# Two-layer modulated trunk: GLA, windowed attention, gated delta network, SwiGLU feed-forward

A Trainium2 kernel in Tile, and a series of changes to it. Each change is traced through the code, then its result is given.

Each of two layers normalises `xs`, projects it with `gemm`, runs `swa`, `gdn` and `gla` into `mix`, adds the gated output projection, and then does the same for a SwiGLU feed-forward. `gemm` streams weights over the sync queue, splits them into high and low `F32R` parts on ScalarE and VectorE, and accumulates three products per contraction block in four `psa` banks, which `evac` reads out. The modulation vectors are computed beside this: `mods` holds small steps that accumulate `w_mod` rows into an `acc` tile, `tick` emits some of them after each `gemm` step, and `need` emits whatever a consumer still lacks. `finish` turns an `acc` tile into shift and scale columns or into a `gate` tile with two 512-column rows, and `closed` keeps `tick` from starting a gate too early. Semaphores are generated from the tile accesses, so what the code has to get right is the order in which tiles of one tag are first written and last read.

## The kernel

This version passes the check below.

~~~python
from collections import deque
from contextlib import ExitStack
import numpy as np
import concourse.bass as bass
import concourse.tile as tile
from concourse import mybir
from concourse._compat import with_exitstack
F32 = mybir.dt.float32
F32R = mybir.dt.float32r
BF16 = mybir.dt.bfloat16
U16 = mybir.dt.uint16
I32 = mybir.dt.int32
AF = mybir.ActivationFunctionType
ALU = mybir.AluOpType
AX = mybir.AxisListType
P = 128
D = 2048
T = 256
NB = T // P
KD = D // P
DEPTH = 2
D_FF = 5632
EPS = 1e-6
ROPE_THETA = 500000.0
LEVELS = (1, 2, 4, 8, 16, 32, 64)
TWO_PI = 2.0 * np.pi
PI_HI = 6.28125
PI_MID = 0.0019350051879882812
PI_LO = float(TWO_PI - 6.28125 - 0.0019350051879882812)
NEG = -1.0e30
K_BLOCKS = (4, 4, 4, 4)
TAIL = 2
FIN_LAG = 4
RATE_IN = (1.3, 0.4)
RATE_A = (0.5, 0.4)
RATE_OUT = (2.0, 0.4)
RATE_FFN = (0.61, 0.25)
AQ, AV, AG, BQ, BK, CQ, CK, CV, CZ = 0, 512, 1024, 1552, 2576, 2832, 3344, 3856, 4368
def _constants():
    i = np.arange(P)
    row, col = i[:, None], i[None, :]
    freq = (ROPE_THETA ** (-np.arange(8) / 8.0)).astype(np.float32)
    parts = {
        "ident": row == col,
        "upper": col >= row,
        "lower": row > col,
        "freq": np.tile(freq[None], (P, 1)),
    }
    for m in LEVELS:
        sib = ((row // m) ^ 1) == (col // m)
        parts[f"up{m}"] = sib & (col > row)
        if m > 1:
            parts[f"lo{m}"] = sib & (row > col)
    keys = np.arange(2 * P)[None, :]
    dist = row + P - keys
    parts["band"] = np.where((dist >= 0) & (dist < P), 0.0, NEG)
    parts = {n: a.astype(np.float32) for n, a in parts.items()}
    where, at = {}, 0
    for n, a in parts.items():
        where[n] = (at, a.shape[1])
        at += a.shape[1]
    return where, np.ascontiguousarray(np.concatenate(list(parts.values()), 1))
CONST_AT, CONSTS = _constants()
N_FULL = 3 * P + 8
SMALL = {}
_at = 0
for _n, _w in (("conv", 48), ("gla_gain", 1), ("gdn_gain", 1), ("b_gk", 256), ("sinks", 16),
               ("a_log", 4), ("dt", 4)):
    SMALL[_n] = (_at, _w)
    _at += _w
SMALL_W = _at
@with_exitstack
def trunk(ctx: ExitStack, tc, x, cT, pos, small, consts, b_mod, w_mod, w_in, w_gk, w_out,
          w_gate, w_up, w_down, final_gain, out):
    nc = tc.nc
    kp = ctx.enter_context(tc.tile_pool(name="kp", bufs=1))
    rawp = ctx.enter_context(tc.tile_pool(name="rawp", bufs=3))
    modp = ctx.enter_context(tc.tile_pool(name="modp", bufs=2))
    wsp = ctx.enter_context(tc.tile_pool(name="wsp", bufs=3))
    accp = ctx.enter_context(tc.tile_pool(name="accp", bufs=2))
    gatep = ctx.enter_context(tc.tile_pool(name="gatep", bufs=2))
    hmp = ctx.enter_context(tc.tile_pool(name="hmp", bufs=28))
    smp = ctx.enter_context(tc.tile_pool(name="smp", bufs=2))
    psa = ctx.enter_context(tc.tile_pool(name="psa", bufs=4, space=bass.MemoryType.PSUM))
    psm = ctx.enter_context(tc.tile_pool(name="psm", bufs=3, space=bass.MemoryType.PSUM))
    psf = ctx.enter_context(tc.tile_pool(name="psf", bufs=1, space=bass.MemoryType.PSUM))
    uid = [0]
    def nm(s):
        uid[0] += 1
        return f"{s}_{uid[0]}"
    def tl(pool, shape, tag, dt=F32, bufs=None):
        return pool.tile(shape, dt, tag=tag, name=nm(tag), bufs=bufs)
    def bank(tag="mm"):
        return tl(psm, [P, 512], tag)
    V, A, G, TE, SY = nc.vector, nc.scalar, nc.gpsimd, nc.tensor, nc.sync
    def bc(ap, n, axis):
        ap = ap.unsqueeze(axis)
        shape = list(ap.shape)
        shape[axis] = n
        return ap.to_broadcast(shape)
    ct = tl(kp, [P, N_FULL], "consts")
    SY.dma_start(ct, consts[:, :N_FULL])
    n_mask = CONSTS.shape[1] - N_FULL
    masks = tl(kp, [P, n_mask], "masks", BF16)
    with tc.tile_pool(name="setup", bufs=1, reuse_waits="tile") as pool:
        m32 = tl(pool, [P, n_mask], "m32")
        SY.dma_start(m32, consts[:, N_FULL:])
        V.tensor_copy(masks, m32)
    c_raw = tl(kp, [P, KD], "c_raw")
    SY.dma_start(c_raw, cT)
    xs = tl(kp, [P, NB, D], "xs")
    def cst(name):
        o, w = CONST_AT[name]
        return ct[:, o:o + w] if o < N_FULL else masks[:, o - N_FULL:o - N_FULL + w]
    ident = cst("ident")
    ones = tl(kp, [P, P], "ones")
    G.memset(ones, 1.0)
    ones_r = tl(kp, [P, P], "ones_r", F32R)
    A.activation(ones_r, ones, AF.Copy)
    eps_t = tl(kp, [P, 1], "eps")
    G.memset(eps_t, EPS)
    c_act = tl(kp, [P, KD], "c_act")
    A.activation(c_act, c_raw, AF.Silu)
    pos_i = tl(kp, [P, NB], "pos_i", I32)
    SY.dma_start(pos_i, pos)
    pos_f = tl(kp, [P, NB], "pos_f")
    V.tensor_copy(pos_f, pos_i)
    ang = tl(kp, [P, NB, 8], "ang")
    V.tensor_tensor(ang, bc(pos_f, 8, 2), bc(cst("freq"), NB, 1), ALU.mult)
    trig = {}
    for name, turn in (("sin", 0.0), ("cos", 0.25)):
        n = tl(kp, [P, NB, 8], "turns" + name)
        V.tensor_scalar(n, ang, float(1.0 / TWO_PI), turn, ALU.mult, ALU.add)
        V.tensor_scalar(n, n, 12582912.0, -12582912.0, ALU.add, ALU.add)
        r = tl(kp, [P, NB, 8], "trig" + name)
        V.scalar_tensor_tensor(r, n, -PI_HI, ang, ALU.mult, ALU.add)
        V.scalar_tensor_tensor(r, n, -PI_MID, r, ALU.mult, ALU.add)
        V.scalar_tensor_tensor(r, n, -PI_LO, r, ALU.mult, ALU.add)
        V.tensor_scalar(r, r, float(TWO_PI * turn), 3.1415925, ALU.add, ALU.min)
        V.tensor_scalar(r, r, -3.1415925, None, ALU.max)
        A.activation(r, r, AF.Sin)
        trig[name] = r
    SY.dma_start(xs, x.rearrange("(b p) d -> p b d", p=P))
    mod_col, gate_row = {}, {}
    SHIFT1, SCALE1, GATE1, SHIFT2, SCALE2, GATE2 = range(6)
    def mod_segment(l, part, k0, nk):
        width = nk * P
        rows = 1024 // width
        st = {}
        def step(i):
            c0 = part * D + k0 * P
            if i == 0:
                st["acc"] = tl(accp, [P, 1024], "acc")
                G.memset(st["acc"][:, :width], 0.0)
                SY.dma_start(st["acc"][0:1, :width], b_mod[l:l + 1, c0:c0 + width])
            acc = st["acc"][:, :width]
            n = min(rows, KD - i)
            raw = tl(modp, [P, 1024], "mraw")[:, :n * width].rearrange("p (a n) -> p a n", a=n)
            SY.dma_start(raw, w_mod[l, i * P:(i + n) * P, c0:c0 + width]
                         .rearrange("(a p) n -> p a n", p=P))
            for a in range(n):
                V.scalar_tensor_tensor(acc, raw[:, a], c_act[:, i + a:i + a + 1], acc,
                                       ALU.mult, ALU.add)
            if i + n == KD:
                fins.append([FIN_LAG, lambda: finish(acc)])
        def finish(acc):
            if part in (GATE1, GATE2):
                g = tl(gatep, [P, 1024], "gate")
                for j in range(width // 512):
                    src = acc[:, j * 512:(j + 1) * 512]
                    t = tl(modp, [P, 2, 512], "mraw", F32R)
                    A.activation(t[:, 0], src, AF.Copy)
                    V.tensor_tensor(t[:, 1], src, t[:, 0].bitcast(F32), ALU.subtract)
                    ps = tl(psf, [P, 512], "fin")
                    for i in range(2):
                        TE.matmul(ps, ones_r, t[:, i], start=i == 0, stop=i == 1)
                    A.activation(g[:, j * 512:(j + 1) * 512], ps, AF.Copy)
                    gate_row[l, part, k0 // 4 + j] = g[:, j * 512:(j + 1) * 512]
                return
            ps = tl(psf, [P, 512], "fin")
            for j in range(nk):
                TE.matmul(ps[:, j:j + 1], acc[:, j * P:(j + 1) * P], ones[:, 0:1],
                          start=True, stop=True)
            t = tl(smp, [P, nk], f"mod{part}_{k0 if l == 0 and part < 2 else k0 // 8}_{nk}")
            if part in (SHIFT1, SHIFT2):
                V.tensor_copy(t, ps[:, :nk])
            else:
                o = (0 if part == SCALE1 else KD) + k0
                V.scalar_tensor_tensor(t, ps[:, :nk], 1.0, gains[:, l, o:o + nk],
                                       ALU.add, ALU.mult)
            for j in range(nk):
                mod_col[l, part, k0 + j] = t[:, j:j + 1]
        return [((l, part), lambda i=i: step(i)) for i in range(0, KD, rows)]
    mods, fins = deque(), deque()
    closed = {(l, p) for l in range(DEPTH) for p in (GATE1, GATE2)} - {(0, GATE1)}
    rate = [0.0, 0.0]
    def tick(weight=1.0):
        rate[0] += rate[1] * weight
        while rate[0] >= 1.0:
            rate[0] -= 1.0
            if mods and mods[0][0] not in closed:
                mods.popleft()[1]()
        for f in fins:
            f[0] -= weight
        while fins and fins[0][0] <= 0:
            fins.popleft()[1]()
    def need(table, key):
        while key not in table:
            if fins:
                fins.popleft()[1]()
            else:
                mods.popleft()[1]()
        return table[key]
    def gemm(segs, ks, lhs, evac, tail=0):
        width = sum(s[2] for s in segs)
        offs = [sum(s[2] for s in segs[:j]) for j in range(len(segs))]
        runs = []
        for (w, c, n), o in zip(segs, offs):
            if runs and runs[-1][0] is w and runs[-1][1] + runs[-1][2] == c:
                runs[-1][2] += n
            else:
                runs.append([w, c, n, o])
        ps = {}
        late = []
        def products(i, k, blk, wh, wl):
            if i == 0:
                for j in range(len(segs)):
                    ps[blk, j] = tl(psa, [P, 512], "acc")
            xh, xl = lhs(k, blk)
            last = i == len(ks) - 1
            for first, (xa, wa) in enumerate(((xh, wh), (xh, wl), (xl, wh))):
                for j, s in enumerate(segs):
                    TE.matmul(ps[blk, j][:, :s[2]], xa, wa[:, offs[j]:offs[j] + s[2]],
                              start=i == 0 and first == 0, stop=last and first == 2)
            if last:
                for j in range(len(segs)):
                    evac(blk, j, ps[blk, j])
        for i, k in enumerate(ks):
            raw = tl(rawp, [P, 1024], "raw")
            for w, c, n, o in runs:
                SY.dma_start(raw[:, o:o + n], w[k * P:(k + 1) * P, c:c + n])
            wh = tl(wsp, [P, 1024], "wh", F32R)
            wl = tl(wsp, [P, 1024], "wl", F32R)
            A.activation(wh[:, :width], raw[:, :width], AF.Copy)
            V.tensor_tensor(wl[:, :width], raw[:, :width], wh[:, :width].bitcast(F32),
                            ALU.subtract)
            products(i, k, 0, wh, wl)
            if i >= len(ks) - tail:
                late.append((i, k, 1, wh, wl))
            else:
                products(i, k, 1, wh, wl)
            tick(width / 1024)
        for a in late:
            products(*a)
    def split(src, scale=None):
        h = tl(hmp, [P, 4, P], "hm", F32R)
        lo = tl(hmp, [P, 4, P], "hm", F32R)
        h2, lo2 = (t.rearrange("p a b -> p (a b)") for t in (h, lo))
        if scale is None:
            A.activation(h2, src, AF.Copy)
            V.tensor_tensor(lo2, src, h2.bitcast(F32), ALU.subtract)
        else:
            A.activation(h2, src, AF.Copy, scale=scale)
            V.scalar_tensor_tensor(lo2, src, scale, h2.bitcast(F32), ALU.mult, ALU.subtract)
        return h, lo
    def transpose4(src):
        ps = bank()
        for j in range(4):
            TE.transpose(ps[:, j * P:(j + 1) * P], src[:, j * P:(j + 1) * P], ident)
        return ps
    def rsqrt(pool, out, v):
        t = tl(pool, list(v.shape), f"rs{v.shape[-1]}")
        oi = out.bitcast(I32)
        V.tensor_scalar(oi, v.bitcast(I32), 1, None, ALU.logical_shift_right)
        V.tensor_scalar(oi, oi, -1.0, 1597463007.0, ALU.mult, ALU.add)
        V.tensor_scalar(v, v, -0.5, None, ALU.mult)
        for _ in range(3):
            V.tensor_tensor(t, out, out, ALU.mult)
            V.tensor_tensor(t, t, v, ALU.mult)
            V.scalar_tensor_tensor(out, t, 1.5, out, ALU.add, ALU.mult)
    ssq = {}
    def square(blk, j):
        if j == 0:
            ssq[blk] = tl(smp, [P, 4], f"ssp{blk}")
        junk = scr[0]()
        A.activation(junk, xs[:, blk, j * 512:(j + 1) * 512], AF.Square,
                     accum_out=ssq[blk][:, j:j + 1])
    def inv_rms(blk):
        s = tl(smp, [P, 1], f"ss{blk}")
        V.tensor_reduce(s, ssq[blk], AX.X, ALU.add)
        V.tensor_scalar(s, s, 1.0 / D, EPS, ALU.mult, ALU.add)
        r = tl(smp, [P, 1], f"rms{blk}")
        rsqrt(smp, r, s)
        return r
    def norm(l, sub, blk, r, js=range(4)):
        res = {}
        for j in js:
            xn = scr[0]()
            V.tensor_scalar(xn, xs[:, blk, j * 512:(j + 1) * 512], r, None, ALU.mult)
            ps = transpose4(xn)
            h32 = scr[0]()
            for i in range(4):
                k = j * 4 + i
                need(mod_col, (l, 3 * sub + 1, k))
                A.activation(h32[:, i * P:(i + 1) * P], ps[:, i * P:(i + 1) * P], AF.Identity,
                             scale=mod_col[l, 3 * sub + 1, k], bias=mod_col[l, 3 * sub, k])
            res[j] = split(h32)
        return res
    scr = [None]
    small_t, wgk_t = {}, {}
    gains = tl(kp, [P, DEPTH, 2 * KD], "gains")
    SY.dma_start(gains, small[:, :, :2 * KD].rearrange("l p n -> p l n"))
    def load_small(l):
        small_t[l] = tl(kp, [P, SMALL_W], "small")
        SY.dma_start(small_t[l], small[l][:, 2 * KD:])
        wgk_t[l] = tl(kp, [16, 256], "wgk")
        SY.dma_start(wgk_t[l], w_gk[l])
    def sm(l, name):
        o, w = SMALL[name]
        return small_t[l][:, o:o + w]
    k0 = 0
    for n in K_BLOCKS:
        for part in (SHIFT1, SCALE1):
            mods.extend(mod_segment(0, part, k0, n))
        k0 += n
    for l in range(DEPTH):
        for parts in ((GATE1,), (SHIFT2, SCALE2), (GATE2,)) if l == 0 else (
                (SHIFT1, SCALE1), (SHIFT2, SCALE2), (GATE1,), (GATE2,)):
            for k0 in (0, 8):
                for part in parts:
                    mods.extend(mod_segment(l, part, k0, 8))
    mix = {}
    def gated(pool, tag, o_ap, zg, blk, group, gain, scale=None):
        junk = tl(pool, [P, 512], tag)
        s = tl(smp, [P, 4], "gss")
        for h in range(4):
            A.activation(junk[:, :P], o_ap[:, h * P:(h + 1) * P], AF.Square,
                         accum_out=s[:, h:h + 1])
        if scale is not None:
            V.tensor_tensor(s, s, scale, ALU.mult)
            V.tensor_tensor(s, s, scale, ALU.mult)
        V.tensor_scalar(s, s, 1.0 / P, EPS, ALU.mult, ALU.add)
        r = tl(smp, [P, 4], "grs")
        rsqrt(smp, r, s)
        if scale is not None:
            V.tensor_tensor(r, r, scale, ALU.mult)
        g = tl(pool, [P, 512], tag)
        for h in range(4):
            V.scalar_tensor_tensor(g[:, h * P:(h + 1) * P], o_ap[:, h * P:(h + 1) * P],
                                   r[:, h:h + 1], zg[:, h * P:(h + 1) * P],
                                   ALU.mult, ALU.mult)
        mix[blk, group] = split(transpose4(g), gain)
    def h4(ap):
        return ap.rearrange("p (h d) -> p h d", h=4)
    def gdn(l, pool, pc, zg, cbca):
        conv = sm(l, "conv")
        hat = {}
        for gi, name in enumerate("qkv"):
            for c2 in range(2):
                ps = bank()
                p3 = ps.rearrange("p (c t) -> p c t", c=2)
                for c in range(2):
                    for blk in range(NB):
                        TE.transpose(p3[:, c, blk * P:(blk + 1) * P],
                                     pc[gi][blk][:, (2 * c2 + c) * P:(2 * c2 + c + 1) * P],
                                     ident)
                y = tl(pool, [P, 2, T], "g")
                for c in range(2):
                    ch = gi * 4 + c2 * 2 + c
                    A.activation(y[:, c], p3[:, c], AF.Copy, scale=conv[:, ch * 4 + 3:ch * 4 + 4])
                    for i in range(3):
                        d = 3 - i
                        V.scalar_tensor_tensor(y[:, c, d:], p3[:, c, :T - d],
                                               conv[:, ch * 4 + i:ch * 4 + i + 1],
                                               y[:, c, d:], ALU.mult, ALU.add)
                A.activation(y, y, AF.Silu)
                hat[name, c2] = y
        neg_a = tl(smp, [P, 4], "neg_a")
        A.activation(neg_a, sm(l, "a_log"), AF.Exp)
        beta, gg = {}, {}
        for blk in range(NB):
            b = tl(smp, [P, 4], f"beta{blk}")
            A.activation(b, cbca[blk][:, 0:4], AF.Exp, scale=-1.0)
            V.tensor_scalar(b, b, 1.0, None, ALU.add)
            V.reciprocal(b, b)
            beta[blk] = b
            u = tl(smp, [P, 4], f"u{blk}")
            V.tensor_tensor(u, cbca[blk][:, 4:8], sm(l, "dt"), ALU.add)
            e = tl(smp, [P, 4], f"e{blk}")
            V.scalar_tensor_tensor(e, u, -1.0, u, ALU.mult, ALU.min)
            A.activation(e, e, AF.Exp)
            s = tl(smp, [P, 4], f"s{blk}")
            V.tensor_scalar(s, e, 2.0, None, ALU.add)
            V.reciprocal(s, s)
            V.tensor_tensor(s, s, e, ALU.mult)
            s2 = tl(smp, [P, 4], f"sq{blk}")
            V.tensor_tensor(s2, s, s, ALU.mult)
            p = tl(smp, [P, 4], f"p{blk}")
            V.tensor_scalar(p, s2, 2.0 / 17.0, 2.0 / 15.0, ALU.mult, ALU.add)
            for n in (13, 11, 9, 7, 5, 3, 1):
                V.tensor_tensor(p, p, s2, ALU.mult)
                V.tensor_scalar(p, p, 2.0 / n, None, ALU.add)
            V.tensor_tensor(p, p, s, ALU.mult)
            V.scalar_tensor_tensor(p, u, 0.0, p, ALU.max, ALU.add)
            V.scalar_tensor_tensor(p, p, -1.0, neg_a, ALU.mult, ALU.mult)
            gg[blk] = p
        ps = bank()
        for ni, name in enumerate("qk"):
            for c2 in range(2):
                sq = tl(pool, [P, 2, T], "g")
                A.activation(sq, hat[name, c2], AF.Square)
                for c in range(2):
                    for blk in range(NB):
                        n = ni * 8 + blk * 4 + c2 * 2 + c
                        TE.matmul(ps[:, n:n + 1], sq[:, c, blk * P:(blk + 1) * P],
                                  ones[:, 0:1], start=True, stop=True)
        ss = tl(smp, [P, 16], "qkss")
        V.tensor_scalar(ss, ps[:, :16], EPS, None, ALU.add)
        norms = tl(smp, [P, 8], "knorm")
        V.tensor_copy(norms, ss[:, 8:])
        rs = tl(smp, [P, 16], "qkrs")
        rsqrt(smp, rs, ss)
        V.tensor_tensor(norms, norms, rs[:, 8:], ALU.mult)
        q_scale = tl(smp, [P, 8], "qscale")
        V.tensor_scalar(q_scale, rs[:, :8], float(P ** -0.5), None, ALU.mult)
        wt = tl(smp, [P, 8], "wt")
        V.tensor_tensor(wt, rs[:, 8:], rs[:, 8:], ALU.mult)
        for blk in range(NB):
            V.tensor_tensor(wt[:, blk * 4:blk * 4 + 4], wt[:, blk * 4:blk * 4 + 4], beta[blk],
                            ALU.mult)
        v_tok = {}
        for blk in range(NB):
            ps = bank()
            v = tl(pool, [P, 512], "g")
            for h in range(4):
                s = slice(h * P, (h + 1) * P)
                TE.transpose(ps[:, s], hat["v", h // 2][:, h % 2, blk * P:(blk + 1) * P], ident)
                A.activation(v[:, s], ps[:, s], AF.Copy,
                             scale=norms[:, blk * 4 + h:blk * 4 + h + 1])
            v_tok[blk] = v
        def ch(name, h, blk):
            return hat[name, h // 2][:, h % 2, blk * P:(blk + 1) * P]
        LT, Tm, U, attn, k_dec, eg = {}, {}, {}, {}, {}, {}
        for blk in range(NB):
            R = tl(pool, [P, 512], "g")
            for h in range(4):
                V.tensor_scalar(R[:, h * P:(h + 1) * P], cst("upper"), gg[blk][:, h:h + 1],
                                None, ALU.mult)
            ps = bank()
            TE.matmul(ps, cst("lower"), R, start=True, stop=True)
            dec = tl(pool, [P, 512], "g")
            A.activation(dec, ps, AF.Exp)
            for h in range(4):
                V.scalar_tensor_tensor(dec[:, h * P:(h + 1) * P], dec[:, h * P:(h + 1) * P],
                                       wt[:, blk * 4 + h:blk * 4 + h + 1], cst("upper"),
                                       ALU.mult, ALU.mult)
            if blk == 0:
                ps = bank()
                for h in range(4):
                    TE.transpose(ps[:, h * P:(h + 1) * P], ch("k", h, 0), ident)
                kd = tl(pool, [P, 512], "g")
                V.tensor_tensor(h4(kd), h4(ps), h4(dec)[:, :, P - 1:P].to_broadcast([P, 4, P]),
                                ALU.mult)
                k_dec = kd
            else:
                ps = bank()
                TE.matmul(ps[:, :4], cst("upper"), gg[blk], start=True, stop=True)
                eg = tl(smp, [P, 4], "eg")
                A.activation(eg, ps[:, :4], AF.Exp)
                neg_eg = tl(smp, [P, 4], "neg_eg")
                V.tensor_scalar(neg_eg, eg, -1.0, None, ALU.mult)
            ps = bank()
            for h in range(4):
                TE.matmul(ps[:, h * P:(h + 1) * P], ch("k", h, blk), ch("k", h, blk),
                          start=True, stop=True)
            lt = tl(pool, [P, 512], "g")
            V.tensor_tensor(lt, ps, dec, ALU.mult)
            LT[blk] = lt
            ps = bank()
            for h in range(4):
                TE.matmul(ps[:, h * P:(h + 1) * P], ch("k", h, blk), ch("q", h, blk),
                          start=True, stop=True)
            at = tl(pool, [P, 512], "g")
            V.tensor_tensor(at, ps, dec, ALU.mult)
            attn[blk] = at
            u = tl(pool, [P, 512], "g")
            V.tensor_tensor(h4(u), h4(lt), bc(cst("up1"), 4, 1), ALU.mult)
            V.tensor_tensor(h4(u), bc(ident, 4, 1), h4(u), ALU.subtract)
            U[blk] = u
            t = tl(pool, [P, 512], "g")
            A.activation(t, transpose4(u), AF.Copy)
            Tm[blk] = t
        for m in LEVELS[1:]:
            for blk in range(NB):
                ps = bank()
                for h in range(4):
                    s = slice(h * P, (h + 1) * P)
                    TE.matmul(ps[:, s], LT[blk][:, s], Tm[blk][:, s], start=True, stop=True)
                m1 = tl(pool, [P, 512], "g")
                V.tensor_tensor(h4(m1), h4(ps), bc(cst(f"lo{m}"), 4, 1), ALU.mult)
                ps = bank()
                if m < LEVELS[-1]:
                    for h in range(4):
                        s = slice(h * P, (h + 1) * P)
                        TE.matmul(ps[:, s], U[blk][:, s], m1[:, s], start=True, stop=True)
                    V.tensor_tensor(Tm[blk], Tm[blk], ps, ALU.subtract)
                    A.activation(U[blk], transpose4(Tm[blk]), AF.Copy)
                else:
                    for h in range(4):
                        s = slice(h * P, (h + 1) * P)
                        TE.matmul(ps[:, s], m1[:, s], U[blk][:, s], start=True, stop=True)
                    V.tensor_tensor(U[blk], U[blk], ps, ALU.subtract)
        state = None
        for blk in range(NB):
            rhs = v_tok[blk]
            if blk == 1:
                ps = bank()
                for h in range(4):
                    s = slice(h * P, (h + 1) * P)
                    TE.matmul(ps[:, s], ch("k", h, 1), state[:, s], start=True, stop=True)
                for h in range(4):
                    s = slice(h * P, (h + 1) * P)
                    V.scalar_tensor_tensor(rhs[:, s], ps[:, s], neg_eg[:, h:h + 1], rhs[:, s],
                                           ALU.mult, ALU.add)
            ps = bank()
            for h in range(4):
                s = slice(h * P, (h + 1) * P)
                TE.matmul(ps[:, s], U[blk][:, s], rhs[:, s], start=True, stop=True)
            vn = tl(pool, [P, 512], "g")
            A.activation(vn, ps, AF.Copy)
            if blk == 0:
                ps = bank()
                for h in range(4):
                    s = slice(h * P, (h + 1) * P)
                    TE.matmul(ps[:, s], k_dec[:, s], vn[:, s], start=True, stop=True)
                state = tl(pool, [P, 512], "g")
                A.activation(state, ps, AF.Copy)
                ps = bank()
                for h in range(4):
                    s = slice(h * P, (h + 1) * P)
                    TE.matmul(ps[:, s], attn[0][:, s], vn[:, s], start=True, stop=True)
                gated(pool, "g", ps, zg[0], 0, 3, sm(l, "gdn_gain"), q_scale[:, 0:4])
            else:
                ps = bank()
                for h in range(4):
                    s = slice(h * P, (h + 1) * P)
                    TE.matmul(ps[:, s], ch("q", h, 1), state[:, s], start=True, stop=True)
                t = tl(pool, [P, 512], "g")
                V.tensor_tensor(h4(t), h4(ps), bc(eg, P, 2), ALU.mult)
                ps = bank()
                for h in range(4):
                    s = slice(h * P, (h + 1) * P)
                    TE.matmul(ps[:, s], attn[1][:, s], vn[:, s], start=True, stop=True)
                V.tensor_tensor(t, t, ps, ALU.add)
                gated(pool, "g", t, zg[1], 1, 3, sm(l, "gdn_gain"), q_scale[:, 4:8])
    def gla(l, pool, qk_tok, v_tok, zg, lr):
        chan = []
        for i in range(2):
            ps = bank()
            p3 = ps.rearrange("p (g t) -> p g t", g=2)
            for g in range(2):
                for blk in range(NB):
                    TE.transpose(p3[:, g, blk * P:(blk + 1) * P],
                                 qk_tok[blk][:, i * T + g * P:i * T + (g + 1) * P], ident)
            y = tl(pool, [P, 2, T], "a")
            A.activation(y.rearrange("p g t -> p (g t)"), ps, AF.Copy,
                         scale=0.125 if i == 0 else 1.0)
            chan.append(y)
        qT, kT = chan
        ps = bank()
        for blk in range(NB):
            TE.transpose(ps[:16, blk * P:(blk + 1) * P], lr[blk], ident)
        lrT = tl(pool, [16, T], "lrT", bufs=1)
        A.activation(lrT, ps[:16, :T], AF.Copy)
        ps = bank()
        for blk in range(NB):
            TE.matmul(ps[:, blk * T:(blk + 1) * T], lrT[:, blk * P:(blk + 1) * P], wgk_t[l],
                      start=True, stop=True)
        z = tl(pool, [P, NB, T], "a")
        V.tensor_tensor(z, ps.rearrange("p (b c) -> p b c", b=NB), bc(sm(l, "b_gk"), NB, 1),
                        ALU.add)
        az = tl(pool, [P, NB, T], "a")
        V.scalar_tensor_tensor(az, z, -1.0, z, ALU.mult, ALU.min)
        A.preload_act_table_set("natural_log_exp_and_others")
        A.activation(az, az, AF.Exp)
        A.activation(az, az, AF.Ln, bias=1.0)
        V.scalar_tensor_tensor(z, z, 0.0, az, ALU.min, ALU.subtract)
        ps = bank()
        for g in range(2):
            for blk in range(NB):
                TE.matmul(ps[:, g * T + blk * P:g * T + (blk + 1) * P],
                          z[:, blk, g * P:(g + 1) * P], cst("upper"), start=True, stop=True)
        b = tl(pool, [P, 2, T], "a")
        A.activation(b.rearrange("p g t -> p (g t)"), ps, AF.Copy)
        Am = [tl(pool, [P, 2, NB, P], "a") for r in range(2)]
        cross = tl(pool, [P, 2, 2, P], "a")
        def level(m):
            if m == 0:
                lhs_t, rhs_t = kT, qT
            else:
                w = 2 * m
                e = tl(pool, [P, 2, T], "a")
                if m == P:
                    V.tensor_tensor(e[:, :, :P], b[:, :, :P],
                                    b[:, :, P - 1:P].to_broadcast([P, 2, P]), ALU.subtract)
                    V.tensor_copy(e[:, :, P:], b[:, :, P:])
                else:
                    bv = b.rearrange("p g (n w) -> p g n w", w=w)
                    V.tensor_tensor(e.rearrange("p g (n w) -> p g n w", w=w), bv,
                                    bv[:, :, :, m - 1:m].to_broadcast([P, 2, T // w, w]),
                                    ALU.subtract)
                A.activation(e, e, AF.Abs)
                A.activation(e, e, AF.Exp, scale=-1.0 / 16.0)
                y = tl(pool, [P, 2, T], "a")
                for src, lo in ((kT, 0), (qT, m)):
                    def view(t):
                        return t.rearrange("p g (n w) -> p g n w", w=w)[:, :, :, lo:lo + m]
                    V.tensor_tensor(view(y), view(src), view(e), ALU.mult)
                lhs_t = rhs_t = y
            for r in range(2):
                rows = slice(64 * r, 64 * r + 64)
                ps = bank()
                if m == P:
                    p3 = ps[:, :T].rearrange("p (g t) -> p g t", g=2)
                    for g in range(2):
                        TE.matmul(p3[:, g], lhs_t[rows, g, :P], rhs_t[rows, g, P:],
                                  start=True, stop=True)
                    A.activation(cross[:, r], p3, AF.Copy)
                    continue
                p4 = ps.rearrange("p (g b t) -> p g b t", g=2, b=NB)
                for g in range(2):
                    for blk in range(NB):
                        s = slice(blk * P, (blk + 1) * P)
                        TE.matmul(p4[:, g, blk], lhs_t[rows, g, s], rhs_t[rows, g, s],
                                  start=True, stop=True)
                a3 = Am[r].rearrange("p g b t -> p (g b) t")
                p3 = ps.rearrange("p (n t) -> p n t", t=P)
                if m == 0:
                    V.tensor_tensor(a3, p3, bc(ident, 4, 1), ALU.mult)
                else:
                    V.copy_predicated(a3, bc(cst(f"up{m}").bitcast(U16), 4, 1), p3)
        for m in (0,) + LEVELS + (P,):
            level(m)
        for blk in range(NB):
            ps = bank()
            for h in range(4):
                o = ps[:, h * P:(h + 1) * P]
                if blk == 1:
                    TE.matmul(o, cross[:, h % 2, h // 2], v_tok[0][:, h * P:(h + 1) * P],
                              start=True, stop=False)
                TE.matmul(o, Am[h % 2][:, h // 2, blk], v_tok[blk][:, h * P:(h + 1) * P],
                          start=blk == 0, stop=True)
            gated(pool, "a", ps, zg[blk], blk, 0, sm(l, "gla_gain"))
    def rope(pool, ap, blk, heads):
        cos, sin = (bc(trig[n][:, blk], heads, 1) for n in ("cos", "sin"))
        x1, x2 = ap[:, :, 0:8], ap[:, :, 8:16]
        t = [tl(pool, [P, heads, 8], f"rope{i}", bufs=1) for i in range(4)]
        V.tensor_tensor(t[0], x1, cos, ALU.mult)
        V.tensor_tensor(t[1], x2, sin, ALU.mult)
        V.tensor_tensor(t[2], x2, cos, ALU.mult)
        V.tensor_tensor(t[3], x1, sin, ALU.mult)
        V.tensor_tensor(x1, t[0], t[1], ALU.subtract)
        V.tensor_tensor(x2, t[2], t[3], ALU.add)
    def swa_keys(pool, kv):
        ps = bank()
        p3 = ps.rearrange("p (g t) -> p g t", g=2)
        for blk in range(NB):
            kv3 = kv[blk].rearrange("p (h d) -> p h d", h=4)
            rope(pool, kv3[:, 0:2], blk, 2)
            dup = tl(pool, [P, 2, 2, 64], "kdup", bufs=1)
            V.tensor_copy(dup, bc(kv3[:, 0:2], 2, 2))
            for g in range(2):
                TE.transpose(p3[:, g, blk * P:(blk + 1) * P],
                             dup[:, g].rearrange("p r d -> p (r d)"), ident)
        kT = tl(pool, [P, 2, T], "kT", bufs=1)
        A.activation(kT.rearrange("p g t -> p (g t)"), ps, AF.Copy, scale=0.125)
        return kT
    def swa(l, pool, blk, g, q_tok, kT, kv):
        rope(pool, q_tok.rearrange("p (h d) -> p h d", h=8), blk, 8)
        qT = tl(pool, [P, 4, P], "b")
        A.activation(qT.rearrange("p a b -> p (a b)"), transpose4(q_tok), AF.Copy)
        nk = (blk + 1) * P
        per = 512 // nk
        mask = cst("band")[:, 2 * P - nk:]
        o_ps = tl(psm, [P, 512], "mm")
        den = tl(smp, [P, 8], "den")
        pT_of = {}
        for i in range(0, 4, per):
            for r in range(2):
                hs = slice(g * 8 + i * 2 + r, g * 8 + (i + per - 1) * 2 + r + 1, 2)
                loc = slice(i * 2 + r, (i + per - 1) * 2 + r + 1, 2)
                sink = sm(l, "sinks")[:, hs]
                rows = slice(64 * r, 64 * r + 64)
                ps = bank()
                for j in range(per):
                    TE.matmul(ps[:, j * nk:(j + 1) * nk], qT[rows, i + j],
                              kT[rows, g, :nk], start=True, stop=True)
                s = tl(pool, [P, per, nk], "b")
                V.tensor_tensor(s, ps.rearrange("p (j k) -> p j k", j=per),
                                bc(mask, per, 1), ALU.add)
                mx = tl(smp, [P, per], f"mx{blk}", bufs=4)
                V.tensor_reduce(mx, s, AX.X, ALU.max)
                V.tensor_tensor(mx, mx, sink, ALU.max)
                neg = tl(smp, [P, per], f"neg{blk}", bufs=4)
                V.tensor_scalar(neg, mx, -1.0, None, ALU.mult)
                tot = tl(smp, [P, per], f"tot{blk}", bufs=4)
                for j in range(per):
                    A.activation(s[:, j], s[:, j], AF.Exp, bias=neg[:, j:j + 1],
                                 accum_out=tot[:, j:j + 1])
                V.tensor_tensor(neg, neg, sink, ALU.add)
                A.activation(neg, neg, AF.Exp)
                V.tensor_tensor(tot, tot, neg, ALU.add)
                V.reciprocal(den[:, loc], tot)
                pT = tl(pool, [P, 512], "b")
                A.activation(pT, transpose4(s.rearrange("p j k -> p (j k)")), AF.Copy)
                for j in range(per):
                    h = (i + j) * 2 + r
                    for kb in range(blk + 1):
                        TE.matmul(o_ps[:, h * 64:(h + 1) * 64],
                                  pT[:, j * nk + kb * P:j * nk + (kb + 1) * P],
                                  kv[kb][:, P + g * 64:P + (g + 1) * 64],
                                  start=kb == 0, stop=kb == blk)
        o = tl(pool, [P, 8, 64], "b")
        V.tensor_tensor(o, o_ps.rearrange("p (h d) -> p h d", h=8), bc(den, 64, 2), ALU.mult)
        mix[blk, 1 + g] = split(transpose4(o.rearrange("p h d -> p (h d)")))
    def add_gated(l, part, blk, j, ps, final):
        t = scr[0]()
        V.tensor_tensor(t, ps, need(gate_row, (l, part, j)), ALU.mult)
        x_j = xs[:, blk, j * 512:(j + 1) * 512]
        V.tensor_tensor(x_j, x_j, t, ALU.add)
        if final:
            square(blk, j)
    def layer(l):
        wi, wo = w_in[l], w_out[l]
        load_small(l)
        closed.discard((l, GATE1))
        blocks, at = [], 0
        for n in (K_BLOCKS if l == 0 else (KD,)):
            blocks.append(range(at, at + n))
            at += n
        h = {0: {}, 1: {}}
        def lhs(k, blk):
            hh, hl = h[blk][k // 4]
            return hh[:, k % 4], hl[:, k % 4]
        def land(first, last, pieces, after=None):
            def evac(blk, j, ps):
                for dst, lo, hi, func in pieces(blk, j):
                    if first:
                        A.activation(dst, ps[:, lo:hi], func if last else AF.Copy)
                    else:
                        V.tensor_tensor(dst, dst, ps[:, lo:hi], ALU.add)
                        if last and func != AF.Copy:
                            A.activation(dst, dst, func)
            return evac
        tiles = {}
        def slot(pool, tag, key, shape=(P, 512), **kw):
            if key not in tiles:
                tiles[key] = tl(pool, list(shape), tag, **kw)
            return tiles[key]
        def both(name):
            return [tiles[name, b] for b in range(NB)]
        gs, bs, as_ = ExitStack(), ExitStack(), ExitStack()
        pg = gs.enter_context(tc.tile_pool(name=f"gdn_{l}", bufs=18, reuse_waits="tile"))
        pb = bs.enter_context(tc.tile_pool(name=f"swa_{l}", bufs=9, side="right",
                                           reuse_waits="tile"))
        scr[0] = lambda: tl(pg, [P, 512], "g")
        def at_b1(blk, j):
            if j == 0:
                return [(slot(pb, "kv", ("kv", blk), (P, T), bufs=2), 0, T, AF.Copy)]
            return [(slot(pb, "b", ("bq0", blk)), 0, 512, AF.Copy)]
        def at_b2(blk, j):
            if j == 0:
                return [(slot(pb, "b", ("bq1", blk)), 0, 512, AF.Copy)]
            return [(slot(pg, "g", ("v", blk)), 0, 512, AF.Copy)]
        def at_c1(blk, j):
            z = slot(pg, "g", ("z", blk))
            if j == 0:
                return [(z[:, :260], 0, 260, AF.Silu)]
            c = slot(smp, f"cbca{blk}", ("cbca", blk), (P, 8))
            return [(z[:, 260:], 0, 252, AF.Silu), (c, 252, 260, AF.Copy)]
        def at_c2(blk, j):
            return [(slot(pg, "g", ("qk"[j], blk)), 0, 512, AF.Copy)]
        def at_a1(blk, j):
            return [(slot(pl, "a", ("gqk" if j == 0 else "gv", blk)), 0, 512, AF.Copy)]
        def at_a2(blk, j):
            z = slot(pl, "a", ("gz", blk))
            if j == 0:
                return [(z[:, :264], 0, 264, AF.Silu)]
            c = slot(smp, f"lr{blk}", ("lr", blk), (P, 16))
            return [(z[:, 264:], 0, 248, AF.Silu), (c, 248, 264, AF.Copy)]
        rate[1] = RATE_IN[l]
        rms = {}
        for bi, ks in enumerate(blocks):
            first, last = bi == 0, bi == len(blocks) - 1
            for blk in range(NB):
                if first:
                    if l == 0:
                        for j in range(4):
                            square(blk, j)
                    rms[blk] = inv_rms(blk)
                h[blk].update(norm(l, 0, blk, rms[blk],
                                   range(ks[0] // 4, (ks[-1] + 1) // 4)))
            gemm([(wi, BK, 256), (wi, BQ, 512)], ks, lhs, land(first, last, at_b1))
            if last:
                kT = swa_keys(pb, both("kv"))
                for blk in range(NB):
                    swa(l, pb, blk, 0, tiles["bq0", blk], kT, both("kv"))
            gemm([(wi, BQ + 512, 512), (wi, CV, 512)], ks, lhs, land(first, last, at_b2))
            if last:
                for blk in range(NB):
                    swa(l, pb, blk, 1, tiles["bq1", blk], kT, both("kv"))
            gemm([(wi, CZ, 260), (wi, CZ + 260, 260)], ks, lhs, land(first, last, at_c1))
            gemm([(wi, CQ, 512), (wi, CK, 512)], ks, lhs, land(first, last, at_c2))
        bs.close()
        rate[1] = RATE_A[l]
        gdn(l, pg, [dict(enumerate(both(n))) for n in "qkv"], both("z"), both("cbca"))
        pl = as_.enter_context(tc.tile_pool(name=f"land_{l}", bufs=6, side="right",
                                            reuse_waits="tile"))
        gemm([(wi, AQ, 512), (wi, AV, 512)], range(KD), lhs, land(True, True, at_a1))
        gemm([(wi, AG, 264), (wi, AG + 264, 264)], range(KD), lhs, land(True, True, at_a2))
        gs.close()
        pw = as_.enter_context(tc.tile_pool(name=f"gla_{l}", bufs=13, reuse_waits="tile"))
        scr[0] = lambda: tl(pw, [P, 512], "s", bufs=4)
        gla(l, pw, both("gqk"), both("gv"), both("gz"), both("lr"))
        def lhs_mix(k, blk):
            mh, ml = mix[blk, k // 4]
            return mh[:, k % 4], ml[:, k % 4]
        rms, h = {}, {}
        def after_w_out(blk, j, ps, half, final):
            add_gated(l, GATE1, blk, half * 2 + j, ps, final)
            if final and half == 1 and j == 1:
                rms[blk] = inv_rms(blk)
                h[blk] = norm(l, 1, blk, rms[blk])
        rate[1] = RATE_OUT[l]
        for ks in (range(4, 16), range(0, 4)):
            final = ks[0] == 0
            for half in range(2):
                gemm([(wo, half * 1024, 512), (wo, half * 1024 + 512, 512)], ks, lhs_mix,
                     lambda blk, j, ps, half=half, final=final: after_w_out(
                         blk, j, ps, half, final),
                     tail=TAIL if final and half else 0)
        as_.close()
        with ExitStack() as st:
            pl = st.enter_context(tc.tile_pool(name=f"ffn_{l}", bufs=1, reuse_waits="tile"))
            scr[0] = lambda: tl(pl, [P, 512], "s", bufs=8)
            def lhs(k, blk):
                hh, hl = h[blk][k // 4]
                return hh[:, k % 4], hl[:, k % 4]
            closed.discard((l, GATE2))
            rate[1] = RATE_FFN[l]
            a = {}
            sg = {}
            def ev_gate(blk, c, ps):
                sg[blk, c] = tl(pl, [P, 512], "s", bufs=8)
                A.activation(sg[blk, c], ps, AF.Silu)
            def ev_up(blk, c, ps):
                t = sg[blk, c]
                V.tensor_tensor(t, t, ps, ALU.mult)
                ps = transpose4(t)
                pool, tag, n = (hmp, "hm", None) if c % 6 < 3 else (pl, "ahl", 12)
                ah, al = (tl(pool, [P, 4, P], tag, F32R, bufs=n) for _ in range(2))
                A.activation(ah.rearrange("p a b -> p (a b)"), ps, AF.Copy)
                V.tensor_tensor(al.rearrange("p a b -> p (a b)"), ps,
                                ah.rearrange("p a b -> p (a b)").bitcast(F32), ALU.subtract)
                a[blk, c] = (ah, al)
            def lhs_a(k, blk):
                ah, al = a[blk, k // 4]
                return ah[:, k % 4], al[:, k % 4]
            wg, wu, wd = w_gate[l], w_up[l], w_down[l]
            for chunks in (range(0, 6), range(6, 11)):
                cs = list(chunks)
                while cs:
                    two, cs = cs[:2], cs[2:]
                    if len(two) == 2:
                        for w, ev in ((wg, ev_gate), (wu, ev_up)):
                            gemm([(w, c * 512, 512) for c in two], range(KD), lhs,
                                 lambda blk, j, ps, ev=ev, two=two: ev(blk, two[j], ps))
                    else:
                        c = two[0]
                        gemm([(wg, c * 512, 512), (wu, c * 512, 512)], range(KD), lhs,
                             lambda blk, j, ps, c=c: (ev_gate, ev_up)[j](blk, c, ps))
                final = chunks[-1] == 10
                for half in range(2):
                    gemm([(wd, half * 1024, 512), (wd, half * 1024 + 512, 512)],
                         [c * 4 + i for c in chunks for i in range(4)], lhs_a,
                         lambda blk, j, ps, half=half, final=final: add_gated(
                             l, GATE2, blk, half * 2 + j, ps, final),
                         tail=TAIL if half and final else 0)
    for l in range(DEPTH):
        layer(l)
    with tc.tile_pool(name="fin", bufs=1, reuse_waits="tile") as pf:
        fg = tl(pf, [P, D], "fg")
        SY.dma_start(fg, final_gain.to_broadcast([P, D]))
        for blk in range(NB):
            r = inv_rms(blk)
            for j in range(2):
                o = tl(pf, [P, 1024], "o", bufs=4)
                V.scalar_tensor_tensor(o, xs[:, blk, j * 1024:(j + 1) * 1024], r,
                                       fg[:, j * 1024:(j + 1) * 1024], ALU.mult, ALU.mult)
                SY.dma_start(out[blk * P:(blk + 1) * P, j * 1024:(j + 1) * 1024], o)
def kernel(**inputs):
    import concourse.bacc as bacc
    from concourse.bass_utils import run_bass_kernel_spmd
    i = {n: np.asarray(a) for n, a in inputs.items()}
    def rows(a):
        return np.broadcast_to(a[:, None, :], (DEPTH, P, a.shape[-1]))
    def chan(a):
        return a.reshape(DEPTH, KD, P).transpose(0, 2, 1)
    small = np.concatenate([
        chan(i["norm1_gain"]), chan(i["norm2_gain"]),
        i["gdn_conv_w"].reshape(DEPTH, 4, 12, P).transpose(0, 3, 2, 1).reshape(DEPTH, P, 48),
        i["gla_norm_gain"][:, :, None], i["gdn_norm_gain"][:, :, None], rows(i["gla_b_gk"]),
        rows(i["swa_sinks"]), rows(i["gdn_a_log"]), rows(i["gdn_dt_bias"])], axis=2)
    arrays = {
        "x": i["x"].reshape(T, D),
        "cT": i["c"].reshape(KD, P).T,
        "pos": i["positions"].reshape(NB, P).T,
        "small": small,
        "consts": CONSTS,
        "b_mod": i["b_mod"], "w_mod": i["w_mod"], "w_in": i["w_in"], "w_gk": i["gla_w_gk"],
        "w_out": i["w_out"], "w_gate": i["ffn_w_gate"], "w_up": i["ffn_w_up"],
        "w_down": i["ffn_w_down"], "final_gain": i["final_norm_gain"].reshape(1, D),
    }
    nc = bacc.Bacc("TRN2", target_bir_lowering=False, num_devices=1)
    named, args = {}, []
    for n, a in arrays.items():
        a = np.ascontiguousarray(a)
        named[f"in_{n}"] = a
        args.append(nc.dram_tensor(f"in_{n}", a.shape, mybir.dt.from_np(a.dtype),
                                   kind="ExternalInput").ap())
    args.append(nc.dram_tensor("out_0", (T, D), F32, kind="ExternalOutput").ap())
    with tile.TileContext(nc) as tc:
        trunk(tc, *args)
    r = run_bass_kernel_spmd(nc, [named], core_ids=[0])
    return r.results[0]["out_0"].reshape(1, T, D)
~~~

## The check

Each version is built for the chip and then run in the instruction-level simulator with its race detector on. The run must end, and the outputs must be finite and agree with the reference within bounds. A version can fail by a data race (a PSUM bank conflict among them), a semaphore race, a deadlock, NaN or inf, wrong values, a read of memory that it has not written, or a refusal by the build. The simulator fills memory that was never written with NaN and refuses most reads of bytes that still belong to an earlier tile. Tile gives a tile its slot at its first write; tiles of one tag take their slots in the order in which the code first writes them, while other ready work may be reordered; a deadlock over slots is found when the kernel is built.

## Change 1, to the kernel above

~~~diff
--- before.py
+++ after.py
@@ -162,7 +162,7 @@
                 V.scalar_tensor_tensor(acc, raw[:, a], c_act[:, i + a:i + a + 1], acc,
                                        ALU.mult, ALU.add)
             if i + n == KD:
-                fins.append([FIN_LAG, lambda: finish(acc)])
+                finish(acc)
         def finish(acc):
             if part in (GATE1, GATE2):
                 g = tl(gatep, [P, 1024], "gate")
@@ -171,7 +171,7 @@
                     t = tl(modp, [P, 2, 512], "mraw", F32R)
                     A.activation(t[:, 0], src, AF.Copy)
                     V.tensor_tensor(t[:, 1], src, t[:, 0].bitcast(F32), ALU.subtract)
-                    ps = tl(psf, [P, 512], "fin")
+                    ps = bank()
                     for i in range(2):
                         TE.matmul(ps, ones_r, t[:, i], start=i == 0, stop=i == 1)
                     A.activation(g[:, j * 512:(j + 1) * 512], ps, AF.Copy)
~~~

The change calls `finish(acc)` as soon as a segment's last step is emitted, where it was queued in `fins`, and gives the gate's broadcast matmuls a `bank()` of `psm` in place of `psf`. Two things are to be checked: whether a `psm` slot can always come free for `finish` where `tick` or `need` emits it, and whether each `gatep` slot's last reader can run before its next `gate` tile is written.

`psm` has three buffers. `tick` runs in `gemm` after `products` returns, and no caller holds a `bank()` tile across a `gemm`: `swa`, `gdn` and `gla` read their banks out before they return. `need` in `add_gated` runs with only `psa` tiles pending. `need` in `norm` runs while one bank, `ps = transpose4(xn)`, awaits its activations. The gate loop takes one bank at a time and reads it with `A.activation(g[:, j * 512:(j + 1) * 512], ps, AF.Copy)` before the next. At most two of three are live in code order.

A gate's two tiles fill both `gatep` slots. `tick` refuses segments in `closed`: `(0, GATE2)` opens after layer 0's output projection, `(1, GATE1)` when layer 1 starts, `(1, GATE2)` after layer 1's output projection. `need` ignores `closed` but stops at its key, and each layer's `SCALE2` stands in `mods` before the gate still closed.

Every `gate` tile is therefore first written, in the code, after the last `add_gated` on its slot. The earliest unissued instruction always finds a slot.

Verdict: it passes the check.

Result: the version passed the check.

## Change 2, to the kernel above

~~~diff
--- before.py
+++ after.py
@@ -831,7 +831,6 @@
             if final and half == 1 and j == 1:
                 rms[blk] = inv_rms(blk)
                 h[blk] = norm(l, 1, blk, rms[blk])
-        rate[1] = RATE_OUT[l]
         for ks in (range(4, 16), range(0, 4)):
             final = ks[0] == 0
             for half in range(2):
@@ -846,7 +845,6 @@
             def lhs(k, blk):
                 hh, hl = h[blk][k // 4]
                 return hh[:, k % 4], hl[:, k % 4]
-            closed.discard((l, GATE2))
             rate[1] = RATE_FFN[l]
             a = {}
             sg = {}
~~~

The change leaves `RATE_A` in force through the output projection and never removes `(l, GATE2)` from `closed`, so `tick` never pops those steps. Two things are to be checked: whether `need` inside `add_gated` pops every `GATE2` step and its `fins` entry before the row is read, and whether the work it emits there can get its `accp`, `modp`, `psf` and `gatep` slots.

`need` loops until its key is in the table and takes `fins` entries before further steps. At 0.5, layer 0 has emitted 111 of the 160 steps ahead of `GATE2` when block 0's `norm` runs, and `need` there emits the other 49. `tick` then stops at `(0, GATE2)`. In the first down projection, `need(gate_row, (0, GATE2, 0))` pops 16 steps and one `fins` entry, and `finish` enters rows 0 and 1. Half 1 does the same for rows 2 and 3. Layer 1's `GATE2` comes out the same way, so no row is read before it exists.

These steps read `w_mod`, `b_mod` and `c_act`, never the `psa` tile being evacuated, so they do not wait on it. Since `fins` drains first, one `acc` is live there out of two. Each `mraw` and `fin` tile is read out before its slot is taken again.

`gatep` held `GATE1`, whose last `add_gated` stands in the output projection, before any `GATE2` write. `(1, GATE1)` opens only in `layer(1)`, after the last `GATE2` read. Code order can always advance.

Verdict: it passes the check.

Result: the version passed the check.

## Change 3, to the kernel above

~~~diff
--- before.py
+++ after.py
@@ -733,7 +733,6 @@
     def layer(l):
         wi, wo = w_in[l], w_out[l]
         load_small(l)
-        closed.discard((l, GATE1))
         blocks, at = [], 0
         for n in (K_BLOCKS if l == 0 else (KD,)):
             blocks.append(range(at, at + n))
~~~

The change drops `closed.discard((l, GATE1))`, so `(1, GATE1)` stays in `closed` and `tick` stops at that segment in `mods`. Two things are to be checked: whether `need` in `add_gated` emits all of layer 1's `GATE1` and then lets `GATE2` follow, and whether the slots those steps take inside the evacuation can be freed without waiting on that same evacuation.

`(0, GATE1)` is subtracted from `closed` at its definition, so only layer 1 differs. Layer 0's feed-forward has weight 264 at 0.61, which allows 161 pops for the 160 steps of `GATE2` and layer 1's shifts and scales, and `tick` stops at `(1, GATE1)`. In layer 1's first output gemm, `need(gate_row, (1, GATE1, 0))` drains `fins`, pops 16 steps and runs `finish`, which enters rows 0 and 1. The second gemm's row 2 brings the other 16. The head is then `(1, GATE2)`, which `closed.discard((l, GATE2))` opens before the feed-forward, so all 64 gate steps are emitted.

`add_gated` calls `scr[0]()` first, but `t` is written only after `need` returns, so it holds no slot meanwhile. The steps read `w_mod`, `b_mod` and `c_act`, and `finish` reads `acc`; none reads the evacuated `ps`. One `acc` of two is live, and `mraw` and `fin` tiles are read out before reuse.

Both `gatep` slots belonged to layer 0's `GATE2`, last read in layer 0's final down projection. Every predecessor is earlier in the code, so nothing waits on this evacuation.

Verdict: it passes the check.

Result: the version passed the check.

## Change 4, on top of change 1

~~~diff
--- before.py
+++ after.py
@@ -32,8 +32,7 @@
 TAIL = 2
 FIN_LAG = 4
 RATE_IN = (1.3, 0.4)
-RATE_A = (0.5, 0.4)
-RATE_OUT = (2.0, 0.4)
+RATE_A = (2.0, 0.4)
 RATE_FFN = (0.61, 0.25)
 AQ, AV, AG, BQ, BK, CQ, CK, CV, CZ = 0, 512, 1024, 1552, 2576, 2832, 3344, 3856, 4368
 def _constants():
@@ -82,8 +81,7 @@
     hmp = ctx.enter_context(tc.tile_pool(name="hmp", bufs=28))
     smp = ctx.enter_context(tc.tile_pool(name="smp", bufs=2))
     psa = ctx.enter_context(tc.tile_pool(name="psa", bufs=4, space=bass.MemoryType.PSUM))
-    psm = ctx.enter_context(tc.tile_pool(name="psm", bufs=3, space=bass.MemoryType.PSUM))
-    psf = ctx.enter_context(tc.tile_pool(name="psf", bufs=1, space=bass.MemoryType.PSUM))
+    psm = ctx.enter_context(tc.tile_pool(name="psm", bufs=4, space=bass.MemoryType.PSUM))
     uid = [0]
     def nm(s):
         uid[0] += 1
@@ -177,7 +175,7 @@
                     A.activation(g[:, j * 512:(j + 1) * 512], ps, AF.Copy)
                     gate_row[l, part, k0 // 4 + j] = g[:, j * 512:(j + 1) * 512]
                 return
-            ps = tl(psf, [P, 512], "fin")
+            ps = bank()
             for j in range(nk):
                 TE.matmul(ps[:, j:j + 1], acc[:, j * P:(j + 1) * P], ones[:, 0:1],
                           start=True, stop=True)
@@ -190,27 +188,22 @@
                                        ALU.add, ALU.mult)
             for j in range(nk):
                 mod_col[l, part, k0 + j] = t[:, j:j + 1]
-        return [((l, part), lambda i=i: step(i)) for i in range(0, KD, rows)]
-    mods, fins = deque(), deque()
-    closed = {(l, p) for l in range(DEPTH) for p in (GATE1, GATE2)} - {(0, GATE1)}
+        return [lambda i=i: step(i) for i in range(0, KD, rows)]
+    mods = deque()
     rate = [0.0, 0.0]
     def tick(weight=1.0):
         rate[0] += rate[1] * weight
         while rate[0] >= 1.0:
             rate[0] -= 1.0
-            if mods and mods[0][0] not in closed:
-                mods.popleft()[1]()
-        for f in fins:
-            f[0] -= weight
-        while fins and fins[0][0] <= 0:
-            fins.popleft()[1]()
-    def need(table, key):
-        while key not in table:
-            if fins:
-                fins.popleft()[1]()
-            else:
-                mods.popleft()[1]()
-        return table[key]
+            if mods:
+                mods.popleft()()
+    def need(l, part, k):
+        while (l, part, k) not in mod_col:
+            mods.popleft()()
+    def gate(l, part, j):
+        while (l, part, j) not in gate_row:
+            mods.popleft()()
+        return gate_row[l, part, j]
     def gemm(segs, ks, lhs, evac, tail=0):
         width = sum(s[2] for s in segs)
         offs = [sum(s[2] for s in segs[:j]) for j in range(len(segs))]
@@ -301,7 +294,7 @@
             h32 = scr[0]()
             for i in range(4):
                 k = j * 4 + i
-                need(mod_col, (l, 3 * sub + 1, k))
+                need(l, 3 * sub + 1, k)
                 A.activation(h32[:, i * P:(i + 1) * P], ps[:, i * P:(i + 1) * P], AF.Identity,
                              scale=mod_col[l, 3 * sub + 1, k], bias=mod_col[l, 3 * sub, k])
             res[j] = split(h32)
@@ -323,12 +316,13 @@
         for part in (SHIFT1, SCALE1):
             mods.extend(mod_segment(0, part, k0, n))
         k0 += n
-    for l in range(DEPTH):
-        for parts in ((GATE1,), (SHIFT2, SCALE2), (GATE2,)) if l == 0 else (
-                (SHIFT1, SCALE1), (SHIFT2, SCALE2), (GATE1,), (GATE2,)):
+    for part in (GATE1, SHIFT2, SCALE2, GATE2):
+        for k0 in (0, 8):
+            mods.extend(mod_segment(0, part, k0, 8))
+    for l in range(1, DEPTH):
+        for part in (SHIFT1, SCALE1, SHIFT2, SCALE2, GATE1, GATE2):
             for k0 in (0, 8):
-                for part in parts:
-                    mods.extend(mod_segment(l, part, k0, 8))
+                mods.extend(mod_segment(l, part, k0, 8))
     mix = {}
     def gated(pool, tag, o_ap, zg, blk, group, gain, scale=None):
         junk = tl(pool, [P, 512], tag)
@@ -725,7 +719,7 @@
         mix[blk, 1 + g] = split(transpose4(o.rearrange("p h d -> p (h d)")))
     def add_gated(l, part, blk, j, ps, final):
         t = scr[0]()
-        V.tensor_tensor(t, ps, need(gate_row, (l, part, j)), ALU.mult)
+        V.tensor_tensor(t, ps, gate(l, part, j), ALU.mult)
         x_j = xs[:, blk, j * 512:(j + 1) * 512]
         V.tensor_tensor(x_j, x_j, t, ALU.add)
         if final:
@@ -733,7 +727,6 @@
     def layer(l):
         wi, wo = w_in[l], w_out[l]
         load_small(l)
-        closed.discard((l, GATE1))
         blocks, at = [], 0
         for n in (K_BLOCKS if l == 0 else (KD,)):
             blocks.append(range(at, at + n))
@@ -831,7 +824,6 @@
             if final and half == 1 and j == 1:
                 rms[blk] = inv_rms(blk)
                 h[blk] = norm(l, 1, blk, rms[blk])
-        rate[1] = RATE_OUT[l]
         for ks in (range(4, 16), range(0, 4)):
             final = ks[0] == 0
             for half in range(2):
@@ -846,7 +838,6 @@
             def lhs(k, blk):
                 hh, hl = h[blk][k // 4]
                 return hh[:, k % 4], hl[:, k % 4]
-            closed.discard((l, GATE2))
             rate[1] = RATE_FFN[l]
             a = {}
             sg = {}
~~~

The change removes `closed` and `fins`, reorders `mods`, uses `RATE_A` 2.0 through layer 0's output projection, and moves all `finish` matmuls into a four-buffer `psm`. Two things are to be checked: whether `gate` tiles emitted before the previous gate's last `add_gated` can wait for `gatep` slots without blocking that read, and whether `finish` results awaiting those slots leave `psm` banks for `gdn`, `gla` and `norm`.

A gate segment takes 16 steps and ends in one `gate` tile, so one gate fills both `gatep` slots. Layer 0's gemms carry weight 52.125 at 1.3, 56.25 at 2.0 and 264 at 0.61, which makes 341 pops, and `need` adds 16. Layer 0 has 192 steps, so 165 of layer 1's are already emitted: 128 shifts and scales, all of `GATE1`, five of `GATE2`. Layer 1's `w_in` gemms, of weight 76.375, add 30 at 0.4, so both `GATE2` finishes are emitted before `gla`. `GATE1` holds both slots until `add_gated` in the output projection.

Each finish's matmuls do not read `g`, so they fill two `bank()` tiles while the first `A.activation(g[:, j * 512:(j + 1) * 512], ps, AF.Copy)`, which is the first write of `g`, waits for `gatep`. Two finishes therefore hold all four `psm` banks, and the first `TE.transpose` of `gla` gets none.

`gla` produces `mix[blk, 0]`, which the `range(0, 4)` gemms read, and their evacuations are the last reads of `GATE1`. The copies wait for the slots, the slots for those reads, the reads for `gla`, and `gla` for the banks.

Verdict: it deadlocks.

Result: the version deadlocked.

~~~text
DeadlockException: Deadlock detected!
Tile gate_2654_12275 (needed by I-12282, InstActivation from kernel.py::175) is waiting for a slot of tag 'gate' of pool 'gatep' (bufs=2); all of that tag's slots are held by gate_2255_10440, gate_2369_11000.
Tile mm_3116_14488 (needed by I-14489, InstMatmult from kernel.py::557) is waiting for a slot of tag 'mm' of pool 'psm' (bufs=4); all of that tag's slots are held by mm_2656_12279, mm_2658_12286, mm_3050_14145, mm_3052_14152.
Tile wh_3284_15297 (needed by I-15299, InstActivation from kernel.py::237) is waiting for a slot of tag 'wh' of pool 'wsp' (bufs=3); all of that tag's slots are held by wh_3271_15239, wh_3278_15261, wh_3281_15279.
[cut]
~~~

## Change 5, on top of change 2

~~~diff
--- before.py
+++ after.py
@@ -32,8 +32,7 @@
 TAIL = 2
 FIN_LAG = 4
 RATE_IN = (1.3, 0.4)
-RATE_A = (0.5, 0.4)
-RATE_OUT = (2.0, 0.4)
+RATE_A = (2.0, 0.4)
 RATE_FFN = (0.61, 0.25)
 AQ, AV, AG, BQ, BK, CQ, CK, CV, CZ = 0, 512, 1024, 1552, 2576, 2832, 3344, 3856, 4368
 def _constants():
@@ -82,8 +81,7 @@
     hmp = ctx.enter_context(tc.tile_pool(name="hmp", bufs=28))
     smp = ctx.enter_context(tc.tile_pool(name="smp", bufs=2))
     psa = ctx.enter_context(tc.tile_pool(name="psa", bufs=4, space=bass.MemoryType.PSUM))
-    psm = ctx.enter_context(tc.tile_pool(name="psm", bufs=3, space=bass.MemoryType.PSUM))
-    psf = ctx.enter_context(tc.tile_pool(name="psf", bufs=1, space=bass.MemoryType.PSUM))
+    psm = ctx.enter_context(tc.tile_pool(name="psm", bufs=4, space=bass.MemoryType.PSUM))
     uid = [0]
     def nm(s):
         uid[0] += 1
@@ -171,13 +169,13 @@
                     t = tl(modp, [P, 2, 512], "mraw", F32R)
                     A.activation(t[:, 0], src, AF.Copy)
                     V.tensor_tensor(t[:, 1], src, t[:, 0].bitcast(F32), ALU.subtract)
-                    ps = tl(psf, [P, 512], "fin")
+                    ps = bank()
                     for i in range(2):
                         TE.matmul(ps, ones_r, t[:, i], start=i == 0, stop=i == 1)
                     A.activation(g[:, j * 512:(j + 1) * 512], ps, AF.Copy)
                     gate_row[l, part, k0 // 4 + j] = g[:, j * 512:(j + 1) * 512]
                 return
-            ps = tl(psf, [P, 512], "fin")
+            ps = bank()
             for j in range(nk):
                 TE.matmul(ps[:, j:j + 1], acc[:, j * P:(j + 1) * P], ones[:, 0:1],
                           start=True, stop=True)
@@ -323,12 +321,13 @@
         for part in (SHIFT1, SCALE1):
             mods.extend(mod_segment(0, part, k0, n))
         k0 += n
-    for l in range(DEPTH):
-        for parts in ((GATE1,), (SHIFT2, SCALE2), (GATE2,)) if l == 0 else (
-                (SHIFT1, SCALE1), (SHIFT2, SCALE2), (GATE1,), (GATE2,)):
+    for part in (GATE1, SHIFT2, SCALE2, GATE2):
+        for k0 in (0, 8):
+            mods.extend(mod_segment(0, part, k0, 8))
+    for l in range(1, DEPTH):
+        for part in (SHIFT1, SCALE1, SHIFT2, SCALE2, GATE1, GATE2):
             for k0 in (0, 8):
-                for part in parts:
-                    mods.extend(mod_segment(l, part, k0, 8))
+                mods.extend(mod_segment(l, part, k0, 8))
     mix = {}
     def gated(pool, tag, o_ap, zg, blk, group, gain, scale=None):
         junk = tl(pool, [P, 512], tag)
@@ -845,6 +844,7 @@
             def lhs(k, blk):
                 hh, hl = h[blk][k // 4]
                 return hh[:, k % 4], hl[:, k % 4]
+            closed.discard((l, GATE2))
             rate[1] = RATE_FFN[l]
             a = {}
             sg = {}
~~~

The change raises layer 0's `RATE_A` to 2.0, merges `psf` into a four-buffer `psm`, reorders the `mods` segments, and restores `closed.discard((l, GATE2))` before the feed-forward. Two things are to be checked: whether `closed` and the new order keep every `gate` tile's first write behind the last read of the `gatep` slot it takes, and whether `finish` can obtain a `psm` bank wherever `need` or `tick` emits it.

`closed` starts as `(0, GATE2)`, `(1, GATE1)`, `(1, GATE2)`. Layer 0 has 160 steps before `GATE2`; 132 are emitted before the output projection, which pops two per tick, so its tick 14 emits the last and `tick` then pops no further step there. `closed.discard((l, GATE2))` stands after the last `add_gated` on `GATE1`. The feed-forward's 161 pops cover `GATE2` and layer 1's 128 shifts and scales, and stop at `(1, GATE1)`, which opens in `layer(1)`. `need` ignores `closed` but ends at its key, and `SCALE2` precedes both layers' closed gates. A queued `finish` only comes later than its steps, so each `gate` write follows the last read of its slot.

`psa` and `psm` with four buffers each use eight banks, the number the Trainium skill's PSUM page gives. No `psm` bank is live at a `tick` or in `add_gated`, and `norm` holds one during `need`; `finish` uses one at a time, so two of four suffice.

`FIN_LAG` of 4 spans eight steps at 2.0, fewer than a segment's 16, so `accp` needs two buffers and has two.

Verdict: it passes the check.

Result: the version passed the check.

## Change 6, on top of change 5

~~~diff
--- before.py
+++ after.py
@@ -160,14 +160,16 @@
                 V.scalar_tensor_tensor(acc, raw[:, a], c_act[:, i + a:i + a + 1], acc,
                                        ALU.mult, ALU.add)
             if i + n == KD:
-                fins.append([FIN_LAG, lambda: finish(acc)])
+                finish(acc)
         def finish(acc):
             if part in (GATE1, GATE2):
                 g = tl(gatep, [P, 1024], "gate")
+                one = g[:, width - 1:width]
+                G.memset(one, 1.0)
                 for j in range(width // 512):
                     src = acc[:, j * 512:(j + 1) * 512]
                     t = tl(modp, [P, 2, 512], "mraw", F32R)
-                    A.activation(t[:, 0], src, AF.Copy)
+                    A.activation(t[:, 0], src, AF.Copy, scale=one)
                     V.tensor_tensor(t[:, 1], src, t[:, 0].bitcast(F32), ALU.subtract)
                     ps = bank()
                     for i in range(2):
@@ -188,27 +190,22 @@
                                        ALU.add, ALU.mult)
             for j in range(nk):
                 mod_col[l, part, k0 + j] = t[:, j:j + 1]
-        return [((l, part), lambda i=i: step(i)) for i in range(0, KD, rows)]
-    mods, fins = deque(), deque()
-    closed = {(l, p) for l in range(DEPTH) for p in (GATE1, GATE2)} - {(0, GATE1)}
+        return [lambda i=i: step(i) for i in range(0, KD, rows)]
+    mods = deque()
     rate = [0.0, 0.0]
     def tick(weight=1.0):
         rate[0] += rate[1] * weight
         while rate[0] >= 1.0:
             rate[0] -= 1.0
-            if mods and mods[0][0] not in closed:
-                mods.popleft()[1]()
-        for f in fins:
-            f[0] -= weight
-        while fins and fins[0][0] <= 0:
-            fins.popleft()[1]()
-    def need(table, key):
-        while key not in table:
-            if fins:
-                fins.popleft()[1]()
-            else:
-                mods.popleft()[1]()
-        return table[key]
+            if mods:
+                mods.popleft()()
+    def need(l, part, k):
+        while (l, part, k) not in mod_col:
+            mods.popleft()()
+    def gate(l, part, j):
+        while (l, part, j) not in gate_row:
+            mods.popleft()()
+        return gate_row[l, part, j]
     def gemm(segs, ks, lhs, evac, tail=0):
         width = sum(s[2] for s in segs)
         offs = [sum(s[2] for s in segs[:j]) for j in range(len(segs))]
@@ -299,7 +296,7 @@
             h32 = scr[0]()
             for i in range(4):
                 k = j * 4 + i
-                need(mod_col, (l, 3 * sub + 1, k))
+                need(l, 3 * sub + 1, k)
                 A.activation(h32[:, i * P:(i + 1) * P], ps[:, i * P:(i + 1) * P], AF.Identity,
                              scale=mod_col[l, 3 * sub + 1, k], bias=mod_col[l, 3 * sub, k])
             res[j] = split(h32)
@@ -724,7 +721,7 @@
         mix[blk, 1 + g] = split(transpose4(o.rearrange("p h d -> p (h d)")))
     def add_gated(l, part, blk, j, ps, final):
         t = scr[0]()
-        V.tensor_tensor(t, ps, need(gate_row, (l, part, j)), ALU.mult)
+        V.tensor_tensor(t, ps, gate(l, part, j), ALU.mult)
         x_j = xs[:, blk, j * 512:(j + 1) * 512]
         V.tensor_tensor(x_j, x_j, t, ALU.add)
         if final:
@@ -732,7 +729,6 @@
     def layer(l):
         wi, wo = w_in[l], w_out[l]
         load_small(l)
-        closed.discard((l, GATE1))
         blocks, at = [], 0
         for n in (K_BLOCKS if l == 0 else (KD,)):
             blocks.append(range(at, at + n))
@@ -844,7 +840,6 @@
             def lhs(k, blk):
                 hh, hl = h[blk][k // 4]
                 return hh[:, k % 4], hl[:, k % 4]
-            closed.discard((l, GATE2))
             rate[1] = RATE_FFN[l]
             a = {}
             sg = {}
~~~

The change removes `closed` and `fins`, runs `finish` at once, and scales the gate's first copy by `one`, a column of `g` set to 1.0 beforehand. Two things are to be checked: whether that earlier first write of `g` can get its `gatep` slot without holding back work the slot's last reader needs, and whether `one` still holds 1.0 at both copies that read it.

Nothing stops `tick` at `GATE2` now. Layer 0's output projection starts with 132 steps emitted, 28 short of `GATE2`, and each of its 32 ticks pops two. `GATE2`'s finishes fall at ticks 22 and 30, the latter inside the fourth and last gemm. The first takes the slot of `GATE1` rows 0 and 1, last read in the third gemm. The second's `G.memset(one, 1.0)` needs the slot of rows 2 and 3, last read by block 1's `add_gated` in the last gemm.

Block 0's `norm` is emitted between them. Its `transpose4` banks follow that finish's two `bank()` tiles in tag `mm`, and these wait for the copy scaled by `one`, hence for the memset. `h32` waits for the transposes, and block 1's `t` follows `h32` in tag `s`. The memset waits for the read, and the read for the memset.

`one` is column 1023, overwritten only after both copies read it, so its value holds. Layer 1's `GATE2` also finishes ahead of its `GATE1` reads, but layer 0 comes first.

Verdict: it deadlocks.

Result: the version deadlocked.

~~~text
DeadlockException: Deadlock detected!
Tile gate_1179_5158 (needed by I-5159, InstMemset from kernel.py::168) is waiting for a slot of tag 'gate' of pool 'gatep' (bufs=2); all of that tag's slots are held by gate_1111_4905, gate_782_3413.
Tile wh_1265_5478 (needed by I-5480, InstActivation from kernel.py::239) is waiting for a slot of tag 'wh' of pool 'wsp' (bufs=3); all of that tag's slots are held by wh_1250_5414, wh_1257_5436, wh_1261_5457.
Tile raw_1274_5533 (needed by I-5534, InstDMACopy from kernel.py::236) is waiting for a slot of tag 'raw' of pool 'rawp' (bufs=3); all of that tag's slots are held by raw_1264_5476, raw_1267_5494, raw_1271_5515.
Tile acc_1338_5853 (needed by I-5854, InstMemset from kernel.py::152) is waiting for a slot of tag 'acc' of pool 'accp' (bufs=2); all of that tag's slots are held by acc_1119_4939, acc_1187_5186.
[cut]
~~~
